# A change to a kernel

A Trainium2 kernel in raw Bass. Each change is traced through the code before it is run; then its result is given, and at the end why.

## The inputs

From the reference program:

~~~python
D_MODEL = 2048
BATCH = 1
SEQ = 256
DEPTH = 1
DEC_BATCH = 8
DEC_SEQ = 4
PAST_LEN = 1024
PAGE_SIZE = 128
MIX_WIDTH = D_MODEL
A_WIDTH = MIX_WIDTH // 2
A_GROUPS = 8
A_CH = A_WIDTH // A_GROUPS
A_CHUNK = 128
B_WIDTH = MIX_WIDTH - A_WIDTH
B_HEADS = 8
B_HEAD_DIM = B_WIDTH // B_HEADS
B_KV_HEADS = 2
B_GQA = B_HEADS // B_KV_HEADS
IDX_HEADS = 16
IDX_DIM = 64
TOPK_MAX = 256
Q_BLOCK = 128
REL_BUCKETS = 32
REL_MAX_DIST = 128
MEM_LEN = 256
MEM_HEADS = 4
MEM_HEAD_DIM = 128
MEM_WIDTH = MEM_HEADS * MEM_HEAD_DIM
N_GROUPS = 4
EXPERTS_PER_GROUP = 4
N_EXPERTS = N_GROUPS * EXPERTS_PER_GROUP
TOP_K_IN_GROUP = 2
EXPERT_FF = 512
EPS = 1e-6
IN_SIZES = (A_WIDTH, A_WIDTH, B_HEADS * B_HEAD_DIM, B_KV_HEADS * B_HEAD_DIM, B_KV_HEADS * B_HEAD_DIM, IDX_HEADS * IDX_DIM, IDX_DIM, IDX_HEADS)
IN_COLS = 2 * A_WIDTH + B_HEADS * B_HEAD_DIM + 2 * B_KV_HEADS * B_HEAD_DIM + IDX_HEADS * IDX_DIM + IDX_DIM + IDX_HEADS
kernel_name = 'hymba_gmlp_dsa_hmoe_decode_step'
~~~

The reference program's inputs, by name, type and shape:

~~~text
x_prompt: float32 [1, 256, 2048]
x_sample: float32 [8, 4, 2048]
cache_k: float32 [1, 80, 128, 2, 128]
cache_v: float32 [1, 80, 128, 2, 128]
cache_idx_k: float32 [1, 80, 128, 64]
cache_mem_k: float32 [1, 8, 256, 4, 128]
cache_mem_v: float32 [1, 8, 256, 4, 128]
page_table: int32 [8, 8]
mem_prompt: float32 [1, 256, 2048]
norm_mix: float32 [1, 2048]
w_in: float32 [1, 2048, 4688]
a_vnorm: float32 [1, 8, 128]
a_ws: float32 [1, 8, 128, 128]
a_b: float32 [1, 8, 128]
b_qnorm: float32 [1, 128]
b_knorm: float32 [1, 128]
rel_bias: float32 [32, 8]
w_out: float32 [1, 2048, 2048]
norm_mem: float32 [1, 2048]
mem_wq: float32 [1, 2048, 512]
mem_wk: float32 [1, 2048, 512]
mem_wv: float32 [1, 2048, 512]
mem_qnorm: float32 [1, 128]
mem_knorm: float32 [1, 128]
mem_wo: float32 [1, 512, 2048]
norm_ffn: float32 [1, 2048]
w_group: float32 [1, 2048, 4]
b_group: float32 [1, 4]
w_router: float32 [1, 2048, 16]
b_router: float32 [1, 16]
w_gate: float32 [1, 16, 2048, 512]
w_up: float32 [1, 16, 2048, 512]
w_down: float32 [1, 16, 512, 2048]
~~~

## The kernel

This version passes the check below. Parts that the changes do not touch are left out, as marked.

~~~python
import numpy as np
import concourse.bass as bass
from concourse import mybir
from contextlib import ExitStack
F32 = mybir.dt.float32
I32 = mybir.dt.int32
U32 = mybir.dt.uint32
ALU = mybir.AluOpType
ACT = mybir.ActivationFunctionType
AX = mybir.AxisListType
D = 2048
T = 256
NB, NS = 8, 4
R = NB * NS
# ... lines 15 to 19 left out
NKEY = PAST + NS
TOPK_P = 64
TOPK_S = 256
NEXP, FF = 16, 512
CAP = 64
NOVF = 8
# ... lines 26 to 31 stand in the diff
BSTAR = PSTAR - NEARLY // 2
NBLK = NBK + NOVF
EMPTY = 512
BIG = 1.0e30
TAKEN = -3.0e38
SCALE = 128.0 ** -0.5
ROWS = (128, 128, R)
# ... lines 39 to 41 left out
for _name, _w in (("ident", 128), ("tril", 128), ("rank", 128), ("ones", 128), ("causal", 128),
                  ("blk", 128), ("pick", 256), ("wmask", 256), ("newmask", 64), ("newcausal", 4),
                  ("relmask", 32), ("tok", 3), ("sub", 1), ("page", 8), ("iota_e", 16), ("iota_b", 8), ("fold", 32), ("iota_r", 64), ("half", 1)):
# ... lines 45 to 54 left out
def shape_constants():
    c = np.zeros((128, NCONST + NT), np.float32)
    def put(name, a):
        at, w = CONST_COLS[name]
        c[:a.shape[0], at:at + w] = a
# ... lines 60 to 62 left out
    put("rank", (p < f).astype(np.float32))
# ... lines 64 to 93 left out
def decode_step(nc, consts, buckets, x_prompt, x_sample, cache_k, cache_v, cache_idx_k, cache_mem_k,
# ... lines 95 to 99 left out
    with ctx:
# ... lines 101 to 113 left out
        def early(w):
            at = cursor[0]
# ... lines 116 to 133 left out
        X = sb("X", 6144)
        hx = X[:, :].rearrange("p (t d) -> p t d", t=3)
# ... lines 136 to 144 left out
        C_ = NC[:, KT * NT:2 * KT * NT]
        mixT = C_[:, :].rearrange("p (k t) -> p k t", k=KT)
        memT = C_[:, 0:4096].rearrange("p (k t) -> p k t", k=KT)
        XNN = sb("XNN", 4400 + 2048)
# ... lines 149 to 160 left out
        natS = sb("natS", 256)
# ... lines 162 to 182 left out
        def cc(name, rows=128):
            at, w = CONST_COLS[name]
            return cst[0:rows, at:at + w]
        ident = cc("ident")
        PS = ctx.enter_context(nc.psum_tensor("PS", [128, 8, 512], F32))
# ... lines 188 to 191 left out
        def S(name):
            if name not in sems:
                sems[name] = ctx.enter_context(nc.semaphore(name))
            return sems[name]
# ... lines 196 to 287 left out
        PSF = PS[:, :, :].rearrange("p b n -> p (b n)")
# ... lines 289 to 307 left out
        AXX = AX.X
# ... lines 309 to 315 left out
        NL = len(LOTS)
        def lot_of(wv, e, part):
            return wv[e, :, part * MSLOT:(part + 1) * MSLOT] if wv is down_v else wv[e, :, part, :]
        xg = nT_[:, 0:D].rearrange("p (b d) -> p b d", b=2)
        XT = C_[:, 1536:2560].rearrange("p (i h r) -> p i h r", i=8, h=2)
        XT2 = mkT[:, 0:1024].rearrange("p (i h r) -> p i h r", i=8, h=2)
        gain_x = gcol[:, 48:64].rearrange("p (h i) -> p i h", h=2).unsqueeze(3).broadcast_to([128, 8, 2, CAP])
        sg, hid = C_[:, 2560:3072], C_[:, 3072:3584]
        hT = C_[:, 3584:3840].rearrange("p (f r) -> p f r", f=4)
        hTs = C_[:, 4416:4416 + 4 * STRIP].rearrange("p (f r) -> p f r", f=4)
        sg_star, hid_star = SQ[:, 0:256], SQ[:, 256:512]
        ysb = XN[:, 0:2048].rearrange("p (b x) -> p b x", b=2)
        tabS = sb("tabS", NBLK, U32)
        tabF = small[:, 256:256 + 3 * NBLK]
        rnk, s32, l32, later = (small[:, 352 + 16 * i:368 + 16 * i] for i in range(4))
# ... lines 331 to 337 left out
        ROW0 = NBK * CAP
# ... lines 339 to 341 left out
        def block_of(p):
            return p if p < NFULL - 1 else NFULL - 1 + (p - NFULL + 1) // 2 if p < PSTAR else BSTAR + (p - PSTAR) // 2 + (p > PSTAR)
        def hidden_of(p):
            return p + 1 + (p > PSTAR)
        def strips_before(p):
            return 2 * (p - NFULL + 1)
        def rows_of(b):
            return XT2 if b == BSTAR + 1 else XT
        COMBINED_IN = {p: p - 1 for p in range(1, NFULL)}
        COMBINED_IN.update({PSTAR: BSTAR - 1, PSTAR + 1: BSTAR, PSTAR + 2: BSTAR + 1})
        ids_nov, ids_exp = ids[0:1, 90:91], ids[0:1, 91:91 + NOVF]
# ... lines 353 to 358 stand in the diff
        MU = len(UNITS)
        UNITS_M = [(t, h, 256) for t in range(2) for h in range(4)]
        NLOT = NEXP * NL
        HELD = [(NLOT - 2 + i) % NRING for i in range(2)]
        SPARE = [i for i in range(NRING) if i not in HELD][:NL]
        FREED = NLOT + NRING - 2
        NCOMB_IN = NCOMB * (NBK - 1)
# ... lines 366 to 371 left out
        LG, order, g_hot, RX, AS = r(3, 20), r(3, 20), r(3, 4), r(3, 5), r(3, 16)
        AA, pairs = r(96), r(480)
        AA3 = AA.rearrange("p (i n) -> p i n", i=6)
        quad_pairs = pairs.rearrange("p (s j k i) -> p s j k i", s=15, j=4, k=2)
        sooner, caps = r(4, 4), r(4)
        lower = SQ[:, 6 * CAP:6 * CAP + 256].rearrange("p (e f) -> p e f", e=16)
        near, block_at, far_row, over_row = r(3, 16), r(16), r(3, 16), r(16)
        e_val, w_tok, r_max, r_sum = r(6), r(6), r(3), r(3)
# ... lines 380 to 386 stand in the diff
        picks, own_lo, own_hi = pairs[:, 320:416], pairs[0:1, 0:128], pairs[0:1, 128:256]
        block = ctx.enter_context(nc.Block())
        class Chain:
            def __init__(self, eng, name):
                self.eng, self.sem, self.n = eng, S(name), 0
# ... lines 392 to 403 left out
        def bc(ap, axis, shape):
            return ap.unsqueeze(axis).broadcast_to(shape)
        @block.sync
        def _(sp):
            for t in range(2):
                sp.dma_start(hx[:, t, :], x_prompt[0, t * 128:(t + 1) * 128, :]).then_inc(S(f"x_in{t}"), 16)
            sp.dma_start(hx[0:R, 2, :], x_sample.rearrange("b s d -> (b s) d")).then_inc(S("x_in2"), 16)
            n = 0
            for kind, c, wv in ITEMS + [("wo", c, wo_v[:, :, c * 512:(c + 1) * 512]) for c in range(4)]:
                if (kind, c) == ("out", 2):
                    rw = routeW.rearrange("p (k n) -> p k n", k=KT)
                    sp.wait_ge(S("routew_zero"), 1)
                    for cols, w in ((rw[:, :, 0:4], w_group), (rw[:, :, 4:20], w_router)):
                        sp.dma_start(cols, w[0].rearrange("(k p) n -> p k n", p=128)).then_inc(S("routew_in"), 16)
                    for cols, b in ((routeB[:, 0:4], b_group), (routeB[:, 4:20], b_router)):
                        sp.dma_start(cols, bass.AP(b.tensor, 0, [[0, 128], [1, b.shape[1]]])).then_inc(S("routew_in"), 16)
                if n == 0:
                    sp.dma_start(W80, wv).then_inc(S("w80_in"), 16)
                    n = 4
                    continue
                for q in range(4 if kind != "wo" else 1):
                    if n >= 2 * NSLOT:
                        sp.wait_ge(S("ring_free"), n - NSLOT + 1)
                    sp.dma_start(slot(n)[:, :, 0:wv.shape[2]], wv[:, 4 * q:4 * q + 4, :])\
                        .then_inc(S(f"ring_in{n % NSLOT}"), 16)
                    n += 1
                    if n == 9:
                        sp.wait_ge(S("x_laid_v"), 4)
                        sp.wait_ge(S("x_laid_a"), 8)
                        sp.dma_start(xts, C_).then_inc(S("xT_saved"), 16)
                        for t in range(2):
                            sp.dma_start(memX[:, t, :], mem_prompt[0, t * 128:(t + 1) * 128, :]).then_inc(S(f"mem_in{t}"), 16)
# ... lines 436 to 452 stand in the diff
            sp.wait_ge(S("moe_free"), FREED)
            with sp.Fori(0, NOVF) as b:
                with sp.If(b < nov):
                    e = sp.value_load(ids[0:1, bass.ds(b + 91, 1)], min_val=0, max_val=NEXP - 1)
                    for i, (wv, part) in enumerate(LOTS):
                        sp.wait_ge(S("moe_free"), b * NL + (FREED - NL + i + 1))
                        sp.dma_start(ring_at[SPARE[i]], lot_of(wv, e, part)).then_inc(S(f"moe_in{SPARE[i]}"), 16)
            for n, (t, x) in enumerate(LAST):
                sp.wait_ge(S("y_ready"), n + 1)
                y, row = (y_prompt, t * 128) if t < 2 else (y_sample, 0)
                sp.dma_start(bass.AP(y.tensor, row * D + 512 * x, [[D, ROWS[t]], [1024, 2], [1, 512]]),
                             hx[0:ROWS[t], t, :].rearrange("p (h x c) -> p h x c", h=2, x=2)[:, :, x, :])\
                    .then_inc(S("y_stored"), 16)
            sp.wait_ge(S("y_stored"), 16 * len(LAST))
        @block.gpsimd
        def _(pool):
# ... lines 469 to 508 left out
            for t in range(3):
                pool.wait_ge(S("row_out"), 4 * t + 4)
                pool.dma_start(nsc[t * 128:t * 128 + ROWS[t], :], hx[0:ROWS[t], t, :]).then_inc(S("n_out"), 16)
            pool.wait_ge(S("n_out"), 48)
            pool.wait_ge(S("tab_ready"), 1)
            pool.wait_ge(S("r_ready"), 1)
            def block_rows(b, buf, done):
# ... lines 516 to 524 stand in the diff
            pool.wait_ge(S("route_ready"), 1)
            nov = pool.value_load(ids_nov, min_val=0, max_val=NOVF)
            for b in range(NOVF):
                with pool.If(nov > b):
                    pool.wait_ge(S("xt_ready"), NBK + b)
                    block_rows(NBK + b, 1, "ov_x")
        @block.tensor
        def _(pe):
# ... lines 533 to 536 left out
            def first_rows():
                for t in range(3):
                    pe.wait_ge(S(f"x_in{t}"), 16)
                    for q in range(4):
# ... lines 541 to 545 left out
                        for i in range(4):
                            k = 4 * q + i
                            last = tr(PS[:, g % 8, 128 * i:128 * i + ROWS[t]], hx[0:ROWS[t], t, 128 * k:128 * k + 128],
                                      ident[0:ROWS[t], 0:ROWS[t]])
# ... lines 550 to 555 left out
            def row_scales():
                pe.wait_ge(S("rs_diag"), 2)
                for t in range(3):
                    last = mm(PS[:, 6, t * 128:t * 128 + ROWS[t]], ones_row[0:ROWS[t], :],
                              rs_diag[0:ROWS[t], t * 128:t * 128 + ROWS[t]], start=True, stop=True)
                last.then_inc(S("rs_bc"), 1)
            def strips(lhs, q, n, ws, width, st, sp_):
                for k in range(4):
                    last = mm(acc(n, 2)[32 * k:32 * k + 32, 0:width], lhs[:, 4 * q + k, T:NT], ws[:, k, 0:width],
                              start=st, stop=sp_)
                return last
            def products(n):
                kind, c, wv = ITEMS[n]
                width = wv.shape[2]
                lhs = {"in": nT, "mk": memT, "mv": memT}[kind]
# ... lines 571 to 854 left out
            pe.nop().then_inc(S("moe_free"), 2)
# ... lines 856 to 894 left out
            for q in range(4):
                next_slot()
                pe.wait_ge(S("h_laid"), 4 * q + 4)
                for h in range(4):
# ... lines 899 to 906 left out
                    if (q, h) == (1, 2):
# ... lines 908 to 913 left out
                        mm(PS[:, 5, 2:2 + R], cc("ones"), sq_tmp[:, T:NT], start=False, stop=True).then_inc(S("h_sums"), 1)
# ... lines 915 to 988 left out
            pe.nop().then_inc(S("moe_free"), 2)
            pe.wait_ge(S("unit_o_free"), len(UNITS_M))
            pe.nop().then_inc(S("moe_free"), 1)
# ... lines 992 to 1013 left out
            pe.nop().then_inc(S("moe_free"), 2)
            pe.wait_ge(S("h_squares"), 4)
            for t in range(3):
                for sq in (sq_sum, sq_tmp):
                    last = mm(PS[0:ROWS[t], 7, t:t + 1], sq[:, t * 128:t * 128 + ROWS[t]], cc("ones")[:, 0:1],
# ... lines 1019 to 1021 left out
            for t in range(3):
                last = mm(PS[0:ROWS[t], 4, 20 * t:20 * t + 20], logitT[:, t * 128:t * 128 + ROWS[t]], cc("fold")[:, 0:20],
                          start=True, stop=True)
            last.then_inc(S("r_ready"), 1)
            def turn_rows(t):
                for q in range(4):
                    g = 4 * t + q
                    if g >= 4:
                        pe.wait_ge(S("row_out"), g - 3)
                    for i in range(4):
                        last = tr(PS[0:ROWS[t], q, 128 * i:128 * i + 128], hT2[:, 4 * q + i, t * 128:t * 128 + ROWS[t]], ident)
                    last.then_inc(S("row_turned"), 1)
            for t in range(3):
# ... lines 1035 to 1045 stand in the diff
                        rows = ROWS[n % 3]
                        last = mm(PS[64 * half:64 * half + 64, bank, 0:z - a], row_hot[0:rows, n, :], blk_tab[0:rows, n, a:z],
                                  start=n == 0, stop=n == 5)
                return last
# ... lines 1050 to 1060 stand in the diff
                    last = put(PS[:, i // 4, (i % 4) * 128:(i % 4) * 128 + 128], xg[:, k, i:D // 2:8], ident)
                return last
            def combine(k, s, banks):
                for half in range(2):
                    rows = slice(64 * half, 64 * half + 64)
                    if s < 4:
# ... lines 1067 to 1074 left out
            def combine_step(k, s):
                if s == 0:
                    if k < NFULL - 1:
                        pe.wait_ge(S("y_out_psum"), k + 1)
                    elif k == BSTAR:
                        pe.wait_ge(S("y_out_psum"), NFULL)
                    else:
                        pe.wait_ge(S("y_strips"), 4 * (k - NFULL + 2 - (k > BSTAR)))
# ... lines 1083 to 1085 left out
            def combine_over(b, s):
                if s == 0:
                    pe.wait_ge(S("y_out_psum"), b + (NFULL + 1))
                pe.wait_ge(S("comb_free"), b * NCOMB_OV + (NCOMB_IN + s))
                for half in range(2):
                    rows = slice(64 * half, 64 * half + 64)
# ... lines 1092 to 1094 left out
            def lots_of(landed, g):
                return [landed(2 * g + half).rearrange("p (k n) -> p k n", k=8) for half in range(2)]
# ... lines 1097 to 1106 left out
            def gate_up(landed, between):
                for kt in range(KT):
# ... lines 1109 to 1112 left out
                    for last in full_products(XT, weights, kt):
                        if kt % 8 == 7:
                            last.then_inc(S("moe_free"), 1)
            def star_gate_up(landed, between):
                for g in range(2):
                    weights = lots_of(landed, g)
                    for kt in range(8 * g, 8 * g + 8):
                        if kt % 3 == 2:
                            between(kt // 3)
                        for last in full_products(XT, weights, kt):
                            pass
                    for kt in range(8 * g, 8 * g + 8):
                        for c, last in enumerate(strip_products(XT2, 0, 3, weights, kt)):
                            if kt % 8 == 7 and c % 2:
                                last.then_inc(S("moe_free"), 1)
            def light_gate_up(x, sub, landed, between):
                for kt in range(KT):
                    if kt % 3 == 2:
                        between(kt // 3)
                    if kt % 8 == 0:
                        weights = lots_of(landed, kt // 8)
                    for c, last in enumerate(strip_products(x, sub, 2, weights, kt)):
                        if kt % 8 == 7 and c % 2:
                            last.then_inc(S("moe_free"), 1)
            def strip_hidden_t(src):
                for f in range(4):
                    for c in range(2):
                        rows = slice(64 + 32 * c, 96 + 32 * c)
                        last = mm(PS[64 * c:64 * c + 64, 3, STRIP * f:STRIP * f + STRIP], src[rows, f:256:4], cst[rows, rows],
# ... lines 1142 to 1148 left out
            def last_combine(t, x, banks):
                for half in range(2):
                    rows = slice(64 * half, 64 * half + 64)
                    last = mm(PS[0:ROWS[t], banks + half, :], slot_w[rows, (NBK - 1) % 2, t * 128:t * 128 + ROWS[t]],
                              ysb[rows, (NBK - 1) % 2, 512 * x:512 * x + 512], start=True, stop=True)
# ... lines 1154 to 1157 left out
                    last = put(PS[:, bank, 64 * f:64 * f + 64], hid[64:128, f:FF:4], cst[64:128, 64:128])
                return last
            def down_products(bank, w, f):
                for x in range(2):
                    for half in range(2):
# ... lines 1163 to 1170 stand in the diff
                    last.then_inc(S("moe_free"), 1)
            def star_down(landed):
                for q in range(2):
                    w = landed(4 + q).rearrange("p (f n) -> p f n", f=2)
                    for f in range(2 * q, 2 * q + 2):
# ... lines 1176 to 1178 left out
                    last.then_inc(S("moe_free"), 1)
            def light_down(bank, landed, done):
                for q in range(2):
                    w = landed(4 + q).rearrange("p (f n) -> p f n", f=2)
                    for f in range(2 * q, 2 * q + 2):
                        last = strip_down(bank, w, f)
                    done(last, q)
            def lots_at(p):
                def landed(i):
                    lot = NL * p + i
                    pe.wait_ge(S(f"moe_in{lot % NRING}"), 16 * (lot // NRING + 1))
# ... lines 1190 to 1202 stand in the diff
                if p == PSTAR:
                    pe.wait_ge(S("xt_laid"), BSTAR + 2)
                    star_gate_up(lots_at(p), gap(p))
                    pe.wait_ge(S("hidden"), PSTAR + 1)
                    hidden_t(2).then_inc(S("ht_ready"), 1)
                    combine_step(COMBINED_IN[p], 4)
                    pe.wait_ge(S("hidden"), PSTAR + 2)
                    strip_hidden_t(hid_star).then_inc(S("ht_ready"), 1)
                    pe.wait_ge(S("ht_laid"), PSTAR + 2)
                    star_down(lots_at(p))
                    continue
# ... lines 1214 to 1220 stand in the diff
                        combine_step(p - 1, 4)
# ... lines 1222 to 1228 stand in the diff
                    pe.wait_ge(S("y_strips"), strips_before(p))
                    block_rows_t(b + 1)
                pe.wait_ge(S("hidden"), hidden_of(p))
                strip_hidden_t(hid).then_inc(S("ht_ready"), 1)
                if b + 1 == BSTAR and sub:
                    block_rows_t(BSTAR + 1)
                if p in COMBINED_IN:
                    combine_step(COMBINED_IN[p], 4)
                if p == NEXP - 1:
# ... lines 1238 to 1240 left out
                    with pe.If(nov > 0):
                        with pe.Fori(0, NOVF) as o:
                            with pe.If(o < nov):
                                def landed(i):
# ... lines 1245 to 1248 left out
                                rows_t(1).then_inc(S("xt_ready"), 1)
                                pe.wait_ge(S("xt_laid"), o + (NBK + 1))
                                gate_up(landed, lambda s: None)
                                pe.wait_ge(S("hidden"), o + (NEXP + 2))
                                hidden_t(2).then_inc(S("ht_ready"), 1)
                                pe.wait_ge(S("ht_laid"), o + (NEXP + 2))
                                down(landed, 0)
# ... lines 1256 to 1259 left out
                if p < NEXP - 1:
                    light_down(4 + sub, lots_at(p), lambda last, q: last.then_inc(S("moe_free"), 1))
                else:
                    light_down(4 + sub, lots_at(p), lambda last, q: last.then_inc(S("y_last"), 1))
# ... lines 1264 to 1267 left out
            for half in range(2):
                rows = slice(64 * half, 64 * half + 64)
# ... lines 1270 to 1274 left out
        def _(act):
# ... lines 1276 to 1281 left out
            act.dma_start(gcol[:, 48:64].rearrange("p (h k) -> p h k", h=2),
                          norm_ffn[0].rearrange("(h p k) -> p h k", h=2, p=128)).then_inc(S("gcol_in"), 16)
            def row_squares():
                for t in range(2):
# ... lines 1286 to 1288 left out
                    A(nT_[:, 0:D], hx[:, t, :], ACT.Square, accum_out=xss[:, t:t + 1]).then_inc(S("rowsq"), 1)
                for t in range(1, 3):
                    for q in range(4):
                        act.wait_ge(S("xr_ready"), 4 * t + q + 1)
                        rows = PS[:, (4 * t + q) % 8, :].rearrange("p (k t) -> p k t", k=4)[:, :, 0:ROWS[t]]
                        A(xT[:, 4 * q:4 * q + 4, t * 128:t * 128 + ROWS[t]], rows, ACT.Copy).then_inc(S("x_laid_a"), 1)
# ... lines 1295 to 1430 left out
            def store_item(n):
# ... lines 1432 to 1436 left out
                pairs = {("in", 9): lambda: [(o_ki[0, 0].rearrange("(t p) d -> p t d", p=128), nat[:, b, :, 0:64]),
# ... lines 1438 to 1464 left out
            def bias_tables():
# ... lines 1466 to 1471 left out
                act.dma_start(toep[:, :, 0:384], bc(TOEP[0:8, :], 1, [8, 128, 384])).then_inc(S("toep_out"), 16)
# ... lines 1473 to 1610 left out
            def rows_out(g):
                t, q = g // 4, g % 4
                act.wait_ge(S("row_turned"), g + 1)
                A(hx[0:ROWS[t], t, 512 * q:512 * q + 512], PS[0:ROWS[t], q, :], ACT.Copy).then_inc(S("row_out"), 1)
            for g in range(12):
# ... lines 1616 to 1621 stand in the diff
                A(sg[64:128, :], PS[0:64, 2, :], ACT.Silu, scale=tabF[0:64, at:at + 1]).then_inc(S("silu"), 1)
            def full_hidden(p, bank):
                act.wait_ge(S("ht_ready"), p + 1)
                A(hT, PS[:, bank, 0:256].rearrange("p (f r) -> p f r", f=4), ACT.Copy).then_inc(S("ht_laid"), 1)
            def strip_hidden(n):
                act.wait_ge(S("ht_ready"), n)
                A(hTs, PS[:, 3, 0:4 * STRIP].rearrange("p (f r) -> p f r", f=4), ACT.Copy).then_inc(S("ht_laid"), 1)
            def strip_rows(b, sub, bank):
                act.wait_ge(S("comb"), NCOMB * (b - 1))
                for x in range(2):
                    last = A(ysb[64 + STRIP * sub:64 + STRIP * sub + STRIP, b % 2, 512 * x:512 * x + 512],
                             PS[64 + 32 * x:96 + 32 * x, bank, :], ACT.Copy)
                last.then_inc(S("y_strips"), 1)
            for p in range(NEXP):
                b, sub = block_of(p), sub_of(p)
                if p < NFULL - 1:
                    full_silu(p)
                    full_hidden(p, 3)
                elif p == PSTAR:
                    full_silu(p)
                    A(sg_star[64:128, :], PS[0:64, 3, 0:256], ACT.Silu,
                      scale=strips[0:64, 0, BSTAR + 2 - NFULL:BSTAR + 3 - NFULL]).then_inc(S("silu"), 1)
                    full_hidden(p, 2)
                    strip_hidden(PSTAR + 2)
                    act.wait_ge(S("moe_free"), NL * p + NRING + NL)
                    strip_rows(BSTAR + 1, 0, 1)
                else:
                    act.wait_ge(S("moe_free"), NL * p + NRING + 4)
                    A(sg[64:128, 0:256], PS[0:64, 2, 0:256], ACT.Silu,
                      scale=strips[0:64, sub, b + 1 - NFULL:b + 2 - NFULL]).then_inc(S("silu"), 1)
                    strip_hidden(hidden_of(p))
                    if p < NEXP - 1:
                        act.wait_ge(S("moe_free"), NL * p + NRING + NL)
# ... lines 1655 to 1657 left out
            with act.Fori(0, NOVF) as b:
                with act.If(b < nov):
                    act.wait_ge(S("moe_free"), b * NL + (FREED + 4))
                    act.wait_ge(S("ov_rs"), b + 1)
                    A(sg[64:128, :], PS[0:64, 2, :], ACT.Silu, scale=over_rs[0:64, :]).then_inc(S("silu"), 1)
                    act.wait_ge(S("ht_ready"), b + (NEXP + 2))
# ... lines 1664 to 1669 left out
        def _(dve):
            V = nc.vector
# ... lines 1672 to 1674 left out
            TT, TS, STT = V.tensor_tensor, V.tensor_scalar, V.scalar_tensor_tensor
# ... lines 1676 to 1683 left out
            def first_rows():
# ... lines 1685 to 1695 left out
                TT(W80, W80, bc(gcol[:, 0:16], 2, [128, KT, 80]), ALU.mult).then_inc(S("x_laid_v"), 1)
# ... lines 1697 to 1705 left out
                for k in range(KT):
                    STT(nT[:, k, :], xT[:, k, :], gcol[:, k:k + 1], PS[:, 6, 0:NT], ALU.mult, ALU.mult).then_inc(S("n_laid"), 1)
# ... lines 1708 to 1720 left out
            def norm_item(n):
# ... lines 1722 to 1730 left out
                elif kind == "mk":
                    x = nat[:, b, :, :].rearrange("p t (g d) -> p (t g) d", d=128)
                    group_norm(x, 0, 8, bc(gh[:, 384:512], 1, [128, 8, 128])).then_inc(S("normed"), 1)
# ... lines 1734 to 1767 left out
            TS(gidx, gsum[:, 0:8], 16.0, cc("sub"), ALU.mult, ALU.add).then_inc(S("gidx_ready"), 1)
            dve.wait_ge(S("rel_in"), 16)
            TT(relX.rearrange("p (h q) -> p h q", h=8), bc(relR, 2, [128, 8, 4]),
               cc("relmask").rearrange("p (h q) -> p h q", h=8), ALU.mult).then_inc(S("rel_ready"), 1)
# ... lines 1772 to 1780 left out
            TT(Wz[0:64, :].rearrange("p (b r) -> p b r", b=8), bc(wiM, 1, [64, 8, 32]),
               cc("wmask", 64).rearrange("p (b r) -> p b r", b=8), ALU.mult).then_inc(S("wz_ready"), 1)
# ... lines 1783 to 1808 left out
            TT(workS[0:R, PAST:NKEY], PSF[0:R, PAST:NKEY], cc("newcausal", R), ALU.add).then_inc(S("scoreS"), 1)
# ... lines 1810 to 1820 left out
            TT(wsN, wsN, bc(cc("tril"), 1, [128, 8, 128]), ALU.mult).then_inc(S("ws_masked"), 1)
            dve.wait_ge(S("biasT_in"), 16)
            def own_unit(u):
# ... lines 1824 to 1831 left out
                V.tensor_reduce(st_neg[:, u % 4:u % 4 + 1], buf, AXX, ALU.max, negate=True).then_inc(S("unit_max"), 1)
                dve.wait_ge(S("unit_exp"), u + 1)
                own(V.reciprocal(st_inv[:, u % 4:u % 4 + 1], st_sum[:, u % 4:u % 4 + 1]))
                TS(buf, buf, st_inv[:, u % 4:u % 4 + 1], None, ALU.mult).then_inc(S("unit_normed"), 1)
# ... lines 1836 to 1840 left out
            between = {7: (8,), 11: (9,), 15: (10, 11)}
# ... lines 1842 to 1853 left out
            TT(maskS[:, PAST:NKEY], maskS[:, PAST:NKEY], cc("newcausal", R), ALU.add).then_inc(S("topkS"), 1)
# ... lines 1855 to 1863 left out
            def sample_max(x):
                dve.wait_ge(S("s_logits"), x + 1)
                V.tensor_reduce(st_neg[:, x:x + 1], PSF[:, 1536 * x:1536 * x + NKEY], AXX, ALU.max, negate=True).then_inc(S("s_max"), 1)
            def sample_probs(x):
# ... lines 1868 to 1870 left out
                TT(PN[:, x * 32:x * 32 + 32].rearrange("p (b s) -> p b s", b=8), bc(PB[:, x, PAST:NKEY], 1, [128, 8, 4]),
                   cc("newmask")[:, x * 32:x * 32 + 32].rearrange("p (b s) -> p b s", b=8), ALU.mult).then_inc(S("s_probs"), 1)
# ... lines 1873 to 1907 left out
            for h in range(4):
                dve.wait_ge(S("q_squared"), h + 1)
                TS(mqTv[:, h, :], PS[:, h, 0:NT], qcol, None, ALU.mult).then_inc(S("q_laid"), 1)
            def by_row(out, x, rs):
                own(TT(out[:, 0:8].rearrange("p (t h) -> p t h", t=2), x[:, 0:8].rearrange("p (t h) -> p t h", t=2),
                       bc(rs[:, 0:2], 2, [128, 2, 4]), ALU.mult))
                own(TT(out[:, 8:136].rearrange("p (h r) -> p h r", h=4), x[:, 8:136].rearrange("p (h r) -> p h r", h=4),
                       bc(rs[:, 2:34], 1, [128, 4, R]), ALU.mult))
# ... lines 1916 to 1928 left out
            def mem_sample_max():
                dve.wait_ge(S("m_qk"), 1)
                V.tensor_reduce(rx[:, 0:1], PS[:, 6, 0:256], AXX, ALU.max, negate=True).then_inc(S("m_max"), 1)
            def mem_sample_norm():
                dve.wait_ge(S("m_exp"), 1)
                own(V.reciprocal(rx[:, 2:3], rx[:, 1:2]))
                TS(PBm, PBm, rx[:, 2:3], None, ALU.mult).then_inc(S("m_probs"), 1)
            for u in range(len(UNITS_M) + 1):
                if u < len(UNITS_M):
# ... lines 1938 to 1941 left out
                    at = slice(u % 4, u % 4 + 1)
                    own(V.tensor_reduce(st_max[:, at], PS[:, u % 2, 0:256], AXX, ALU.max))
                    STT(st_neg[:, at], st_max[:, at], -1.0, q_rs[:, 4 * t + h:4 * t + h + 1], ALU.mult, ALU.mult)\
# ... lines 1945 to 1948 left out
                if v >= 0:
                    at = slice(v % 4, v % 4 + 1)
                    dve.wait_ge(S("unit_exp"), MU + v + 1)
                    own(V.reciprocal(st_inv[:, at], st_sum[:, at]))
                    TS(SQv[:, v % 4, :], SQv[:, v % 4, :], st_inv[:, at], None, ALU.mult).then_inc(S("unit_normed"), 1)
                if u == 3:
                    mem_sample_max()
                if u == 4:
# ... lines 1957 to 1962 stand in the diff
            own(TS(caps, cc("iota_e")[:, 0:4], float(CAP), None, ALU.mult))
            for k in range(KT):
                if k % 4 < 3:
                    dve.wait_ge(S("h_sum"), 12 + k // 4 * 3 + k % 4 + 1)
                else:
# ... lines 1968 to 1975 left out
            for t in range(3):
                own(STT(LG[0:ROWS[t], t, :], PS[0:ROWS[t], 4, 20 * t:20 * t + 20], xrs[0:ROWS[t], t:t + 1], routeB[0:ROWS[t], :],
# ... lines 1978 to 1980 left out
            own(TT(quad_pairs[:, :, :, 0, :], bc(quads, 2, pair), bc(quads, 3, pair), ALU.is_gt))
            own(TT(quad_pairs[:, :, :, 1, :], bc(quads, 2, pair), bc(quads, 3, pair), ALU.is_equal))
            own(TT(quad_pairs[:, :, :, 1, :], quad_pairs[:, :, :, 1, :], bc(sooner, 1, pair), ALU.mult))
            own(V.tensor_reduce(order.rearrange("p t n -> p (t n)"), pairs.rearrange("p (s x) -> p s x", x=8), AXX, ALU.add))
            own(TS(g_hot, order[:, :, 0:4], 0.0, None, ALU.is_equal))
            def chosen(out, t, n, places, op):
                x = order[0:n, t, 4:20].rearrange("p t (g e) -> p t g e", g=4)
                return STT(out.rearrange("p t (g e) -> p t g e", g=4), x, places, bc(g_hot[0:n, t, :], 3, list(x.shape)), op, ALU.mult)
            own(chosen(AS[:, 0:2, :], slice(0, 2), 128, 1.0, ALU.is_le))
            chosen(AS[0:R, 2:3, :], slice(2, 3), R, 1.0, ALU.is_le).then_inc(S("picked"), 1)
            for i in range(2):
                own(chosen(AA3[:, 3 * i:3 * i + 3, :], slice(0, 3), 128, float(i), ALU.is_equal))
            picks3 = picks.rearrange("p (i n) -> p i n", i=6)
            def both(ap):
                return bc(ap, 1, [128, 2, 3, 16])
            def per_pick(ap):
                return ap.rearrange("p (i t) n -> p i t n", i=2)
            own(TT(per_pick(picks3), per_pick(AA3), both(LG[:, :, 4:20]), ALU.mult))
            own(V.tensor_reduce(e_val, picks3, AXX, ALU.add))
# ... lines 2000 to 2015 stand in the diff
            own(V.tensor_reduce(extra, more.rearrange("p (e m) -> p e m", e=16), AXX, ALU.add))
            own(TT(below.rearrange("p (e f) -> p e f", e=16), bc(extra, 1, [128, 16, 16]), lower, ALU.mult))
            own(V.tensor_reduce(under, below.rearrange("p (e f) -> p e f", e=16), AXX, ALU.add))
            own(STT(over_row, under, float(CAP), limit, ALU.mult, ALU.subtract))
            own(TS(beyond, rnk, float(1 - NFULL), 0.0, ALU.add, ALU.max))
            own(TS(place, rnk, float(CAP), float(-ROW0), ALU.mult, ALU.add))
            own(STT(place, beyond, float(STRIP - CAP), place, ALU.mult, ALU.add))
            own(TT(place, place, later, ALU.add))
            own(STT(place, s32, BSTAR * CAP / STRIP, place, ALU.mult, ALU.add))
            own(TT(block_at, place, over_row, ALU.subtract))
            own(TT(near, rank, bc(limit, 1, [128, 3, 16]), ALU.is_lt))
            own(TT(far_row, rank, bc(over_row, 1, [128, 3, 16]), ALU.add))
            own(TT(near, near, bc(block_at, 1, [128, 3, 16]), ALU.mult))
            own(TT(far_row, far_row, near, ALU.add))
            own(TT(per_pick(picks3), per_pick(AA3), both(far_row), ALU.mult))
            own(V.tensor_reduce(e_val, picks3, AXX, ALU.add))
# ... lines 2032 to 2043 stand in the diff
            own(STT(r_sum, RX[:, :, 4], 1.0, r_sum, ALU.add, ALU.mult))
            own(V.reciprocal(w_tok[:, 0:3], r_sum))
            own(TT(w_tok[:, 3:6], RX[:, :, 4], w_tok[:, 0:3], ALU.mult))
# ... lines 2047 to 2061 stand in the diff
            def add_rows(s, banks=6):
                t, x = s // 2, s % 2
                if s < 4:
                    out = hx[:, t, :].rearrange("p (h x c) -> p h x c", h=2, x=2)[:, :, x, :]
                    return TT(out, out, PS[:, banks:banks + 2, :], ALU.add)
                for x in range(2):
                    out = hx[0:R, 2, :].rearrange("p (h x c) -> p h x c", h=2, x=2)[:, :, x, :]
                    last = TT(out, out, PS[32 * x:32 * x + 32, banks:banks + 2, :], ALU.add)
                return last
            def combined(k, steps):
# ... lines 2072 to 2082 stand in the diff
            own(TT(lo, bc(under[0:1, :], 1, [1, 8, 16]), bc(cc("iota_b", 1), 2, [1, 8, 16]), ALU.is_le))
            own(TT(hi, bc(upto[0:1, :], 1, [1, 8, 16]), bc(cc("iota_b", 1), 2, [1, 8, 16]), ALU.is_gt))
            own(TT(lo, lo, hi, ALU.mult))
            own(TT(lo, lo, bc(cc("iota_e", 1), 1, [1, 8, 16]), ALU.mult))
            own(V.tensor_reduce(r_own, lo, AXX, ALU.add))
            V.tensor_copy(ids_exp, r_own).then_inc(S("route_ready"), 1)
            for sub in range(2):
                for c in range(4):
                    rows = 64 * (c // 2) + STRIP * sub
                    V.tensor_copy(strips[32 * c:32 * c + 32, sub, :],
                                  tabF[rows:rows + STRIP, 2 * NBLK + NFULL - 1:2 * NBLK + NBK])
            def block_weights(b):
                slot_weights(b % 2, tabF[:, b:b + 1], tabF[:, NBLK + b:NBLK + b + 1])
            def full_hidden(p):
                dve.wait_ge(S("silu"), p + 1)
                at = 2 * NBLK + block_of(p)
                STT(hid[64:128, :], PS[64:128, 2, :], tabF[64:128, at:at + 1], sg[64:128, :],
                    ALU.mult, ALU.mult).then_inc(S("hidden"), 1)
            def full_rows(p):
                dve.wait_ge(S("moe_free"), NL * p + NRING + NL)
                V.tensor_copy(ysb[:, block_of(p) % 2, :], PSF[:, 2048:3072]).then_inc(S("y_out_psum"), 1)
            def strip_rows(b, sub, bank):
                for x in range(2):
                    last = V.tensor_copy(ysb[STRIP * sub:STRIP * sub + STRIP, b % 2, 512 * x:512 * x + 512],
                                         PS[32 * x:32 * x + 32, bank, :])
                last.then_inc(S("y_strips"), 1)
            def next_rows(b, x):
                dve.wait_ge(S("xt_ready"), b + 1)
                lay_rows(x).then_inc(S("xt_laid"), 1)
            for p in range(NEXP):
# ... lines 2113 to 2115 left out
                if p < NFULL - 1 or p == PSTAR or sub:
                    block_weights(b)
                if p < NFULL - 1:
# ... lines 2119 to 2121 left out
                    next_rows(p + 1, XT)
                    full_rows(p)
                elif p == PSTAR:
                    full_hidden(p)
                    dve.wait_ge(S("silu"), PSTAR + 2)
# ... lines 2127 to 2131 left out
                else:
# ... lines 2133 to 2141 left out
                    if p < NEXP - 1:
                        dve.wait_ge(S("moe_free"), NL * p + NRING + NL)
                        strip_rows(b, sub, 4 + sub)
            nov = dve.value_load(ids_nov, min_val=0, max_val=NOVF)
            with dve.Fori(0, NOVF) as b:
                with dve.If(b < nov):
                    dve.wait_ge(S("xt_ready"), b + (NBK + 1))
                    lay_rows().then_inc(S("xt_laid"), 1)
                    slot_weights(0, tabF[:, bass.ds(b + NBK, 1)], tabF[:, bass.ds(b + (NBLK + NBK), 1)])
                    TS(over_rs, cc("ones")[:, 0:1], tabF[:, bass.ds(b + (2 * NBLK + NBK), 1)], None, ALU.mult).then_inc(S("ov_rs"), 1)
                    dve.wait_ge(S("silu"), b + (NEXP + 2))
                    STT(hid[64:128, :], PS[64:128, 2, :], over_rs[64:128, :], sg[64:128, :], ALU.mult, ALU.mult)\
                        .then_inc(S("hidden"), 1)
                    dve.wait_ge(S("moe_free"), b * NL + (FREED + NL))
                    V.tensor_copy(ysb[:, 0, :], PSF[:, 0:1024]).then_inc(S("y_out_psum"), 1)
# ... lines 2157 to 2194 left out
~~~

## The check

Each version is built for the chip and then run in the instruction-level simulator with its race detector on. The run must end, and the outputs must be finite and agree with the reference within bounds. A version can fail by a data race, a semaphore race, a deadlock, NaN or inf, wrong values, a read of memory that it has not written, or a refusal by the build. The simulator fills memory that was never written with NaN and refuses most reads of bytes that still belong to an earlier tile. The race detector takes semaphore waits and drains, with what follows from them, as order. Queue order serves between TensorE's matmuls and transposes, except in the row-tile case below; on another engine it does not order a compute instruction's write after an earlier compute instruction's read, whatever the distance. It also counts as data races, when nothing orders them, two engines on one PSUM bank and 32-partition quadrant, reads included; two matmuls from different row tiles of one tiling mode into one bank and quadrant; and two Pool instructions in which different Q7 cores both read or both write the same 16 partitions, the cores being counted from each operand's start partition. A wait on an engine's compute instruction covers its earlier compute instructions. Most reads of SBUF or PSUM bytes last written under another tensor's name are refused, padding included.

## Change 1, to the kernel above

~~~diff
--- before.py
+++ after.py
@@ -26,6 +26,7 @@
 STRIP = 32
 NLIGHT = 5
 NEARLY = 2
+NFIXED = 2
 NFULL = NEXP - NLIGHT
 PSTAR = NFULL - 1 + NEARLY
 NBK = NFULL + (NLIGHT + 1) // 2
@@ -353,6 +354,7 @@
         ids_order = ids[0:1, 16:32]
         ids_slot, ids_blk = ids[:, 80:86], ids[:, 108:114]
         row_hot = SQ[:, 0:6 * CAP].rearrange("p (n r) -> p n r", n=6)
+        hot0, rank0, passed0 = natS[:, 64:256].rearrange("p (t r) -> p t r", t=3), natS[:, 24:27], natS[:, 28:31]
         blk_tab = SQ[:, 6 * CAP:6 * (CAP + 3 * NBLK)].rearrange("p (n b) -> p n b", n=6)
         blk_tok, blk_wgt, blk_rs = (blk_tab[:, :, NBLK * i:NBLK * (i + 1)] for i in range(3))
         blk_hot = SQ[:, 6 * CAP + 18 * NBLK:6 * CAP + 24 * NBLK].rearrange("p (n b) -> p n b", n=6)
@@ -380,7 +382,7 @@
         extra, under, upto = r(16), r(16), r(16)
         r_own = r(8)[0:1, :]
         more, below = pairs[:, 0:64], pairs[:, 64:320]
-        fuller = pairs[:, 64:64 + 225].rearrange("p (e f) -> p e f", e=15)
+        fuller = pairs[:, 64:64 + (NEXP - NFIXED) ** 2].rearrange("p (e f) -> p e f", e=NEXP - NFIXED)
         fill, limit, beyond = pairs[:, 416:432], pairs[:, 416:432], pairs[:, 432:448]
         at_place, who = pairs[0:1, 432:448], pairs[0:1, 0:256].rearrange("p (n e) -> p n e", n=16)
         place, excess = pairs[:, 448:464], pairs[:, 464:480]
@@ -436,17 +438,15 @@
             sp.wait_ge(S("stored_in6"), 16 * 5)
             for e in range(NEXP):
                 expert = e
-                if e == 1:
+                if e == NFIXED:
                     sp.wait_ge(S("hot_ready"), 3)
-                if e:
+                if e >= NFIXED:
                     expert = sp.value_load(ids_order[:, e:e + 1], min_val=0, max_val=NEXP - 1)
                 for i, (wv, part) in enumerate(LOTS):
                     lot = NL * e + i
                     sp.wait_ge(S("moe_free"), lot + 1)
                     if lot == 4:
                         sp.wait_ge(S("stored_mv0"), 16)
-                    if lot == 7:
-                        sp.wait_ge(S("xg_in0"), 16)
                     sp.dma_start(ring_at[lot % NRING], lot_of(wv, expert, part)).then_inc(S(f"moe_in{lot % NRING}"), 16)
             sp.wait_ge(S("route_ready"), 1)
             nov = sp.value_load(ids_nov, min_val=0, max_val=NOVF)
@@ -516,9 +516,7 @@
                 nc.gpsimd.indirect_dma_start(xg[:, buf, :], None, nsc.rearrange("t (h d) -> (t h) d", h=2),
                                              bass.IndirectOffsetOnAxis(ap=tabS[:, b:b + 1], axis=0),
                                              bounds_check=2 * NT - 1, oob_is_err=False).then_inc(S(done), 16)
-            for b in range(NBK):
-                if b == 1:
-                    pool.wait_ge(S("xg_in0"), 16)
+            for b in range(1, NBK):
                 if b >= 2:
                     pool.wait_ge(S("xt_ready"), b - 1)
                 block_rows(b, b % 2, f"xg_in{b % 2}")
@@ -1035,11 +1033,11 @@
                 turn_rows(t)
             pe.wait_ge(S("picked"), 1)
             for at, lhs, a, z in ((0, "rank", 0, 48), (16, "ones", 0, 32), (32, "ones", 0, 16)):
-                mm(PS[:, 5, at:at + z - a], cc(lhs), AS[:, :, :].rearrange("p t e -> p (t e)")[:, a:z], start=at == 0, stop=at == 32)
+                last = mm(PS[:, 5, at:at + z - a], cc(lhs), AS[:, :, :].rearrange("p t e -> p (t e)")[:, a:z], start=at == 0, stop=at == 32)
+            last.then_inc(S("moe_free"), 2)
             for t in range(3):
                 last = mm(PS[:, 5, 48:64], cc("ones"), AS[:, t, :], start=t == 0, stop=t == 2)
-            last.then_inc(S("rank_ready"), 1)
-            pe.nop().then_inc(S("moe_free"), 2)
+            last.then_inc(S("route_sum"), 1)
             def slot_table(bank, a, z):
                 for half in range(2):
                     for n in range(6):
@@ -1050,11 +1048,16 @@
             def keep_clock(n):
                 for i in range(n):
                     mm(PS[:, 6, :], ident, cst[:, 128:640], start=True, stop=True)
-            keep_clock(8)
+            pe.wait_ge(S("row_out"), 12)
             pe.wait_ge(S("hot_ready"), 1)
-            slot_table(7, 0, NBLK).then_inc(S("tab_sum"), 1)
-            pe.wait_ge(S("hot_ready"), 2)
-            slot_table(4, NBLK, 3 * NBLK).then_inc(S("tab_sum"), 1)
+            for x in range(2):
+                for t in range(3):
+                    for half in range(2):
+                        at = half * 1024 + x * 512
+                        last = mm(PS[64 * half:64 * half + 64, 2 + x, :], hot0[0:ROWS[t], t, :], hx[0:ROWS[t], t, at:at + 512],
+                                  start=t == 0, stop=t == 2)
+                last.then_inc(S("route_sum"), 1)
+            keep_clock(1)
             def rows_t(k):
                 for i in range(8):
                     put = tr if i else mm
@@ -1163,8 +1166,10 @@
                         last = mm(PS[64 * half:64 * half + 64, bank + x, :], hT[:, f, :],
                                   w[:, f % 2, half * 1024 + x * 512:half * 1024 + x * 512 + 512], start=f == 0, stop=f == 3)
                 return last
-            def down(landed, bank=4):
+            def down(landed, bank=4, between=lambda: None):
                 for q in range(2):
+                    if q:
+                        between()
                     w = landed(4 + q).rearrange("p (f n) -> p f n", f=2)
                     for f in range(2 * q, 2 * q + 2):
                         last = down_products(bank, w, f)
@@ -1190,13 +1195,21 @@
                     return ring_at[lot % NRING]
                 return landed
             def block_rows_t(b):
-                pe.wait_ge(S(f"xg_in{b % 2}"), 16 * (b // 2 + 1))
                 if b:
+                    pe.wait_ge(S(f"xg_in{b % 2}"), 16 * ((b + 1) // 2))
                     pe.wait_ge(S("xt_laid"), b)
+                else:
+                    pe.wait_ge(S("row_out"), 14)
                 rows_t(b % 2).then_inc(S("xt_ready"), 1)
-            keep_clock(5)
             block_rows_t(0)
+            keep_clock(1)
+            def tables(s):
+                if s == 2:
+                    pe.wait_ge(S("hot_ready"), 2)
+                    slot_table(7, 0, 3 * NBLK).then_inc(S("route_sum"), 1)
             def gap(p):
+                if p == 0:
+                    return tables
                 return lambda s: combine_step(COMBINED_IN[p], s) if p in COMBINED_IN and s < 4 else None
             for p in range(NEXP):
                 b, sub = block_of(p), sub_of(p)
@@ -1214,7 +1227,8 @@
                 pe.wait_ge(S("xt_laid"), b + 1)
                 if p < NFULL - 1:
                     gate_up(lots_at(p), gap(p))
-                    block_rows_t(p + 1)
+                    if p:
+                        block_rows_t(p + 1)
                     pe.wait_ge(S("hidden"), p + 1)
                     hidden_t().then_inc(S("ht_ready"), 1)
                     if p:
@@ -1222,7 +1236,7 @@
                     pe.wait_ge(S("ht_laid"), p + 1)
                     if p:
                         pe.wait_ge(S("y_out_psum"), p)
-                    down(lots_at(p))
+                    down(lots_at(p), between=(lambda: None) if p else (lambda: block_rows_t(1)))
                     continue
                 light_gate_up(rows_of(b), sub, lots_at(p), gap(p))
                 if sub and b + 1 < NBK:
@@ -1616,6 +1630,10 @@
                 rows_out(g)
             act.wait_ge(S("r_shifted"), 1)
             A(RX, RX, ACT.Exp).then_inc(S("r_exp"), 1)
+            for x in range(2):
+                act.wait_ge(S("route_sum"), x + 2)
+                A(xg[:, 0, 512 * x:512 * x + 512], PS[:, 2 + x, :], ACT.Copy).then_inc(S("row_out"), 1)
+            act.wait_ge(S("tab_ready"), 2)
             def full_silu(p):
                 at = 2 * NBLK + block_of(p)
                 act.wait_ge(S("moe_free"), NL * p + NRING + 4)
@@ -1957,6 +1975,7 @@
                     mem_sample_norm()
             own(V.memset(route, 0.0))
             own(V.memset(small[:, 352:416], 0.0))
+            own(V.memset(rnk[:, 1:NFIXED], 1.0))
             own(TT(sooner, bc(cc("iota_e")[:, 0:4], 1, [128, 4, 4]), bc(cc("iota_e")[:, 0:4], 2, [128, 4, 4]), ALU.is_lt))
             dve.wait_ge(S("unit_pt"), len(UNITS_M))
             own(TT(lower, bc(cc("iota_e"), 1, [128, 16, 16]), bc(cc("iota_e"), 2, [128, 16, 16]), ALU.is_lt))
@@ -2000,16 +2019,20 @@
             own(TT(RX[:, :, 4], e_val[:, 3:6], e_val[:, 0:3], ALU.subtract))
             own(V.tensor_reduce(r_max, LG[:, :, 0:4], AXX, ALU.max))
             TT(RX[:, :, 0:4], LG[:, :, 0:4], bc(r_max, 2, [128, 3, 4]), ALU.subtract).then_inc(S("r_shifted"), 1)
-            dve.wait_ge(S("rank_ready"), 1)
+            own(TS(passed0, AS[:, :, 0], -float(EMPTY), float(EMPTY), ALU.mult, ALU.add))
+            dve.wait_ge(S("route_sum"), 1)
             rank = PS[:, 5, 0:48].rearrange("p (t e) -> p t e", t=3)
             count = PS[:, 5, 48:64]
+            own(TT(rank0, rank[:, :, 0], passed0, ALU.add))
+            TT(hot0, bc(cc("iota_r"), 1, [128, 3, CAP]), bc(rank0, 2, [128, 3, CAP]), ALU.is_equal).then_inc(S("hot_ready"), 1)
             own(STT(fill, count, 32.0, cc("iota_e"), ALU.mult, ALU.add))
-            each = [128, 15, 15]
-            own(TT(fuller, bc(fill[:, 1:16], 1, each), bc(fill[:, 1:16], 2, each), ALU.is_gt))
-            own(V.tensor_reduce(rnk[:, 1:16], fuller, AXX, ALU.add))
-            own(TS(s32[:, 1:16], rnk[:, 1:16], 0.0, float(STRIP), ALU.is_equal, ALU.mult))
-            own(TS(l32[:, 1:16], rnk[:, 1:16], float(NFULL - 1), float(CAP - STRIP), ALU.is_ge, ALU.mult))
-            own(TS(later[:, 1:16], rnk[:, 1:16], float(PSTAR), float(CAP + STRIP), ALU.is_ge, ALU.mult))
+            ranked, each = slice(NFIXED, NEXP), [128, NEXP - NFIXED, NEXP - NFIXED]
+            own(TT(fuller, bc(fill[:, ranked], 1, each), bc(fill[:, ranked], 2, each), ALU.is_gt))
+            own(V.tensor_reduce(rnk[:, ranked], fuller, AXX, ALU.add))
+            own(STT(rnk[:, ranked], rnk[:, ranked], 0.0, rnk[:, ranked], ALU.is_gt, ALU.add))
+            own(TS(s32[:, ranked], rnk[:, ranked], 0.0, float(STRIP), ALU.is_equal, ALU.mult))
+            own(TS(l32[:, ranked], rnk[:, ranked], float(NFULL - 1), float(CAP - STRIP), ALU.is_ge, ALU.mult))
+            own(TS(later[:, ranked], rnk[:, ranked], float(PSTAR), float(CAP + STRIP), ALU.is_ge, ALU.mult))
             own(STT(limit, s32, float(CAP), l32, ALU.add, ALU.subtract))
             own(TT(excess, count, limit, ALU.subtract))
             own(TT(more.rearrange("p (e m) -> p e m", e=16), bc(excess, 2, [128, 16, 4]), bc(caps, 1, [128, 16, 4]), ALU.is_gt))
@@ -2032,12 +2055,17 @@
             own(TS(ids_slot, e_val, 1.0, float(ROW0), ALU.mult, ALU.add))
             own(TS(ids_blk, ids_slot, 6, None, ALU.logical_shift_right))
             own(TS(ids_slot, ids_slot, CAP - 1, None, ALU.bitwise_and))
+            def lay_rows(x=XT):
+                return TT(x, PSF[:, 0:1024].rearrange("p (i h r) -> p i h r", i=8, h=2), gain_x, ALU.mult)
+            dve.wait_ge(S("gcol_in"), 16)
+            dve.wait_ge(S("xt_ready"), 1)
+            lay_rows().then_inc(S("xt_laid"), 1)
             own(TT(blk_hot, bc(cc("iota_r")[:, 0:NBLK], 1, [128, 6, NBLK]), bc(ids_blk, 2, [128, 6, NBLK]), ALU.is_equal))
             own(TT(row_hot, bc(cc("iota_r"), 1, [128, 6, CAP]), bc(ids_slot, 2, [128, 6, CAP]), ALU.is_equal))
             def by_token(out, ap):
                 x = [128, 2, 3, NBLK]
                 return TT(per_pick(out), per_pick(blk_hot), ap.unsqueeze(1).unsqueeze(3).broadcast_to(x), ALU.mult)
-            by_token(blk_tok, cc("tok")).then_inc(S("hot_ready"), 1)
+            own(by_token(blk_tok, cc("tok")))
             own(by_token(blk_rs, xrs))
             dve.wait_ge(S("r_exp"), 1)
             own(V.tensor_reduce(r_sum, RX[:, :, 0:4], AXX, ALU.add))
@@ -2047,15 +2075,14 @@
             TT(blk_wgt, blk_hot, bc(w_tok, 2, [128, 6, NBLK]), ALU.mult).then_inc(S("hot_ready"), 1)
             own(STT(at_place, later[0:1, :], 1.0 / (CAP + STRIP), rnk[0:1, :], ALU.mult, ALU.add))
             own(STT(at_place, s32[0:1, :], PSTAR / STRIP, at_place, ALU.mult, ALU.add))
-            dve.wait_ge(S("tab_sum"), 1)
-            own(TS(tabS[:, :], PS[:, 7, 0:NBLK], 2.0, cc("half"), ALU.mult, ALU.add))
-            V.tensor_copy(tabF[:, 0:NBLK], PS[:, 7, 0:NBLK]).then_inc(S("tab_ready"), 1)
             own(TT(who, bc(at_place, 1, [1, 16, 16]), bc(cc("iota_e", 1), 2, [1, 16, 16]), ALU.is_equal))
             own(TT(who, who, bc(cc("iota_e", 1), 1, [1, 16, 16]), ALU.mult))
             own(V.tensor_reduce(at_place, who, AXX, ALU.add))
             V.tensor_copy(ids_order, at_place).then_inc(S("hot_ready"), 1)
-            dve.wait_ge(S("tab_sum"), 2)
-            own(V.tensor_copy(tabF[:, NBLK:3 * NBLK], PS[:, 4, 0:2 * NBLK]))
+            dve.wait_ge(S("route_sum"), 4)
+            TS(tabS[:, :], PS[:, 7, 0:NBLK], 2.0, cc("half"), ALU.mult, ALU.add).then_inc(S("tab_ready"), 1)
+            V.tensor_copy(tabF, PS[:, 7, 0:3 * NBLK]).then_inc(S("tab_ready"), 1)
+            dve.wait_ge(S("tab_ready"), 2)
             dve.wait_ge(S("iota_in"), 16)
             def slot_weights(k, token, weight):
                 return TS(slot_w[:, k, :], iota_t, token, weight, ALU.is_equal, ALU.mult)
@@ -2072,11 +2099,6 @@
                 for s in steps:
                     dve.wait_ge(S("comb"), NCOMB * k + s + 1)
                     add_rows(s).then_inc(S("comb_free"), 1)
-            def lay_rows(x=XT):
-                return TT(x, PSF[:, 0:1024].rearrange("p (i h r) -> p i h r", i=8, h=2), gain_x, ALU.mult)
-            dve.wait_ge(S("gcol_in"), 16)
-            dve.wait_ge(S("xt_ready"), 1)
-            lay_rows().then_inc(S("xt_laid"), 1)
             own(TT(upto, under, extra, ALU.add))
             own(V.tensor_copy(ids_nov, upto[0:1, 15:16]))
             lo, hi = (ob.rearrange("p (b e) -> p b e", b=8) for ob in (own_lo, own_hi))
~~~

### Trace

1. Hunks in order:
- Constants: NFIXED = 2.
- Views: hot0 = natS[:,64:256], rank0 = natS[:,24:27], passed0 = natS[:,28:31]. `fuller` becomes 14x14.
- sync: expert 1 is loaded statically, and the `xg_in0` wait before lot 7 goes.
- gpsimd: the gathers start at block 1.
- tensor: `moe_free` +2 sits on the last rank matmul. `rank_ready` and `tab_sum` become `route_sum`. Expert 0's rows come from one-hot matmuls in banks 2 and 3. The table is one product in bank 7 inside gate_up(0). block_rows_t(1) moves into down(0).
- scalar: two copies PSUM to xg buffer 0 raise `row_out` to 13 and 14, then a wait on `tab_ready` 2.
- vector: memset of rnk[:,1:2], hot0, new ranking, earlier lay_rows, one table read.

2. Ranking. The constants give NFULL = 11, PSTAR = 12, NBK = 14, NBLK = 22. Does every place 0..15 still get exactly one expert? Experts 2..15 get raw ranks 0..13. `STT(rnk, 0.0, rnk, is_gt, add)` maps 0 to 0 and 1..13 to 2..14. `at_place` adds 12 where s32 is set and 1 where rnk >= 12. So 0 goes to 12, 2..11 stay, and 12..14 go to 13..15. Expert 0 holds 0 from the memset of small[:,352:416]. Expert 1 holds 1 from the later memset, with s32, l32 and later zero. All 16 places are filled once, and place 1 is expert 1, as the static load assumes. Five experts stay light (rnk 10..14).

3. Row placement for expert 1: place = 1*64 - ROW0, limit = 0+64-0. That is block 1, and block_of(1) = 1. `fuller` ends at column 64+196 = 260, clear of fill at 416.

4. Can overflow now exceed NOVF = 8? There are 576 picks. n overflow blocks over m full experts need 64n + m rows, so nine need more than 576. The star needs 33 more rows instead of 1. A light expert overflows at 33 rows, but nine ranked ones are then at least as full: 14*33 = 462, leaving 114 rows for experts 0 and 1 together, far from nine blocks. With experts 0 and 1 both at 288 the need is 4+4 = 8. It fits.

5. hot0. passed0 = 512 - 512*AS, rank0 = rank + passed0, hot0 = (iota_r == rank0). A non-pick gives at least 512, never below 64. For t = 2 and partitions above 31, AS is zero from the route memset, and PE reads only 0:ROWS[t]. AS was written by `chosen`, one part without `own`; the later `own` waits cover it. The operands are SBUF from partition 0, or one PSUM input (rank), which is legal on VectorE. Rank sums are complete at `route_sum` 1.

6. natS. Could an earlier DMA store or engine read of natS still be open when DVE writes columns 24..30 and 64..255? The lines using natS are left out. Nothing printed uses it at this stage, and nothing printed shows a conflict. This stays a residual risk.

7. One-hot product. PE waits `row_out` 12 (hx complete, banks 0..3 read out) and `hot_ready` 1. Output partition 64*half+r, bank 2+x, holds hx[token, 1024*half+512*x ...]. The gather used view "(t h) d" with index 2*token+half, so xg[:,0,512x:512x+512] receives the same bytes. Each half starts at t = 0. The halves are different quadrants, and the Trainium skill's PSUM page says the clear covers only the bank by the quadrants written, so interleaving them is harmless. Operand heights 128, 128, 32 into 64 output rows are those of slot_table, whose K pattern is the same.

8. `route_sum`: count gives 1, x = 0 gives 2, x = 1 gives 3, table gives 4, all from PE. ACT waits for 2 then 3, DVE for 1 then 4. While ACT reads bank 2, PE writes bank 3. While ACT reads bank 3, PE runs keep_clock in bank 6 and then waits `row_out` 14. DVE reads bank 5 meanwhile, and PE does not touch 5 until down(0). No shared bank.

9. Block 0 path. PE waits `row_out` 14, writes banks 0 and 1, and raises `xt_ready` to 1. DVE waits 1, lays XT, and raises `xt_laid` to 1. gate_up(0) waits b+1 = 1. Bank 2 is rewritten only after ACT's copies, since PE waited for 14. The gcol wait moved with lay_rows.

10. Is there a cycle through the table? DVE reaches `hot_ready` 2 after `xt_ready` 1 and `r_exp`; ACT issues Exp before its `route_sum` waits. PE in gate_up(0) calls tables(s), and s = 2 waits `hot_ready` 2, which needs nothing later from PE. The call positions inside gate_up are partly left out; the sibling loops use kt//3 at kt%3 == 2, reaching 2 at kt = 8. DVE waits `route_sum` 4, raises `tab_ready` to 1 and 2, and ACT proceeds to full_silu(0). Closed with no cycle.

11. Table width 66 in bank 7. blk_tab is SQ[:,384:780] and blk_hot 780:912, disjoint. tabF = small[:,256:322] has the same order (token, weight, scale). tabF used to be visible to ACT through the later `xt_laid`; since lay_rows moved ahead, the new `act.wait_ge(S("tab_ready"), 2)` supplies that order. DVE itself waits 2. Pool waits only 1, raised by the tabS write it reads. Bank 7 is next written by combine steps at p = 1 at the earliest, after `y_out_psum` 1, which DVE issues after its table read.

12. Gather counts. Block 1 is xg_in1 16, block 2 xg_in0 16, block 3 xg_in1 32, block 13 xg_in1 112. PE waits 16*((b+1)//2): 16, 16, 32, 112, all matching. Gather 2 overwrites buffer 0 after `xt_ready` 1, hence after PE's reads and ACT's writes. Gather 3 waits `xt_ready` 2.

13. down(0) at q = 1 calls block_rows_t(1): `xg_in1` 16, `xt_laid` 1, banks 0 and 1, separate from open groups in 4 and 5. It needs gather 1, which needs `tab_ready` 1, `n_out` 48 and `r_ready`, all earlier. DVE at p = 0 does full_hidden, next_rows(1) on `xt_ready` 2, then full_rows on `moe_free` 15. PE needs no DVE event between q = 0 and the end except `xt_laid` 1. XT is rewritten only after gate_up(0). No deadlock.

14. hx reuse. DVE's add_rows changes hx after the one-hot reads (`route_sum` 4) and after the nsc copy (`n_out` to gather 1 to PE to `comb`). Ordered.

15. Sync. Increments of `moe_free` before the experts are 2+2+1+2+2 = 9, and lot 8 waits 9. Attaching +2 to the last rank matmul is a completion signal, which the Trainium skill's PSUM page denies to a nop. Did lot 7's `xg_in0` wait protect slot 7? It implied the table read, `row_out` 12 and the hx copies, but neither the weight table nor later SQ reads. `moe_free` 8 still follows `picked` and turn_rows on PE. ring_at's layout is left out; no printed line puts anything live in that slot. Expert 2 waits `hot_ready` 3, raised by ids_order with no dependence on later loads.

16. Weighing. Counts, banks and placements all close. Left open are the left-out owners of natS and of ring slot 7. The riskiest new access is ACT's write of xg buffer 0 with PE's read after it, closed by `pe.wait_ge(S("row_out"), 14)`. The forecast is a pass.

Verdict before the run: it passes the check (chance of passing: 77 in 100).

### Result

The version passed the check. It also gave the right result on a Trainium2 chip.

## Why change 1 passed

A near version failed with a data race:

~~~text
RaceCondition: Single-core race (core 0)
WRITE(XNN) without proper synchronization with prior op READ(XNN) which is PE instruction #1827, but this WRITE is only synchronized with PE instructions through #1818. The current op is SDMA packets on HWDGE queue of SP (qSPDynamicHW) engines 0,1,2,3,4,5,6,7,8,9,10,11,12,13,14,15 (#86 on engine 0).
Prior Instruction I-3364 :  PE Matmult wait:S[row_out]>=7 out=[dt.float32@PS_set+1024:[[4096, 32], [1, 128]]] in=[dt.float32@cst_set:[[1513, 128], [1, 128]], dt.float32@XNN_set+2560:[[6448, 128], [1, 32]]] start_tensor_calc=True stop_tensor_calc=True is_transpose=True tile_size=(128, 32) tile_position=(0, 0) 
[cut]
~~~

From that version to this one:

~~~diff
--- before.py
+++ after.py
@@ -1034,9 +1034,9 @@
             pe.wait_ge(S("picked"), 1)
             for at, lhs, a, z in ((0, "rank", 0, 48), (16, "ones", 0, 32), (32, "ones", 0, 16)):
-                mm(PS[:, 5, at:at + z - a], cc(lhs), AS[:, :, :].rearrange("p t e -> p (t e)")[:, a:z], start=at == 0, stop=at == 32)
+                last = mm(PS[:, 5, at:at + z - a], cc(lhs), AS[:, :, :].rearrange("p t e -> p (t e)")[:, a:z], start=at == 0, stop=at == 32)
+            last.then_inc(S("moe_free"), 2)
             for t in range(3):
                 last = mm(PS[:, 5, 48:64], cc("ones"), AS[:, t, :], start=t == 0, stop=t == 2)
             last.then_inc(S("route_sum"), 1)
-            pe.nop().then_inc(S("moe_free"), 2)
             def slot_table(bank, a, z):
                 for half in range(2):
~~~

The weak place is the reload of the early ring slots. Before the change, lot 7 also waited on `xg_in0`. Gather 0 was issued only after the `n_out` copies, which need `row_out` 12, so all of `turn_rows` had been read out. The change removes that gather and that wait, and `moe_free` alone must then cover the PE reads.

The near version raised it by `pe.nop().then_inc(S("moe_free"), 2)`. Its message names an SP DMA write into XNN against PE #1827, a transpose waiting `row_out>=7`. That is g = 10 of `turn_rows(2)` (bank 2, 32 rows), reading XNN; the write was ordered only through #1818. Lots 7 and 8 wait for 8 and 9, the two counts that only the last increment of 2+2+1+2+2 = 9 gives. The DMA is likely lot 7, since the message does not name the lot.

The passing version puts `last.then_inc(S("moe_free"), 2)` on the last rank matmul. The deciding rule is the Trainium skill's PSUM page: an increment on a nop is no completion signal, one on the matmul is, and MATMULs complete in program order. The transposes come earlier in that order, so lots 7 and 8 follow them.

The trace in hindsight. The forecast was right. Step 15 decided it: it saw that lot 7 had lost `row_out` 12 and that the increment now sits on a matmul, "a completion signal", after `turn_rows`.

Step 4 is false where one light overflow gives "14*33 = 462, leaving 114". Ten ranked experts at 33 rows make 330, leaving 246, and 462 needs all five light ones to overflow. The bound of 8 still holds.

Steps 6, 10 and 15 leaned on left-out lines: natS's users, `gate_up`'s call positions and `ring_at`. The near message shows that XNN was live under an early ring load. The pass settles all three doubts for the simulator; the chip run gave the right result.

To carry over. When a change removes a DMA wait that also happened to order a buffer's reuse, check that the semaphore left guarding the reload still covers the last read: where the last reading engine itself raises it, the increment has to sit on its own compute instruction (here a matmul) or an explicit drain, at or after its last read, and not on a nop, unless a wait or an explicit drain that covers that read stands before the nop.
